# A change to a kernel

A Trainium2 kernel in Tile. Each change is traced through the code before it is run; then its result is given, and at the end why.

## The inputs

From the reference program:

~~~python
D_MODEL = 1024
BATCH = 1
SEQ = 128
DEPTH = 1
DEC_BATCH = 1
DEC_SEQ = 1024
PAST_LEN = 128
GRID_W = 64
HEAD_DIM = 64
ATTN_WIDTH = D_MODEL // 2
N_Q_HEADS = ATTN_WIDTH // HEAD_DIM
N_KV_HEADS = N_Q_HEADS // 4
KV_GROUP = N_Q_HEADS // N_KV_HEADS
AXIS_DIM = HEAD_DIM // 2
ROPE_THETA = 10000.0
ATTN_SCALE = HEAD_DIM ** -0.5
Q_BLOCK = 128
MLSTM_WIDTH = D_MODEL - ATTN_WIDTH
MLSTM_HEADS = 4
MLSTM_DK = MLSTM_WIDTH // MLSTM_HEADS
MLSTM_DV = MLSTM_DK
CHUNK = 128
D_FF = -(-8 * D_MODEL // (3 * 256)) * 256
EPS = 1e-6
F32 = jnp.float32
SPLIT_WIDTHS = [N_Q_HEADS * HEAD_DIM, N_KV_HEADS * HEAD_DIM, N_KV_HEADS * HEAD_DIM,
                MLSTM_WIDTH, MLSTM_WIDTH, MLSTM_WIDTH, MLSTM_WIDTH, 4 * MLSTM_HEADS]
N_IN = sum(SPLIT_WIDTHS)
SPLIT_POINTS = [int(v) for v in np.cumsum(SPLIT_WIDTHS)[:-1]]
kernel_name = 'hybrid_gqa_mlstm_diffusion_step'
_drawn_inputs = setup_inputs
def setup_inputs(seed: int = 0) -> dict:
    key = jax.random.key(seed)
    ks = jax.random.split(key, 24)
    nrm = lambda k, shape, s=1.0: jax.random.normal(k, shape, F32) * s
    base_gate = jnp.array([0.0, 1.0, 0.0, 1.0], F32)[:, None] * jnp.linspace(3.0, 6.0, MLSTM_HEADS, dtype=F32)[None, :]
    return {
        'x_prompt': nrm(ks[0], (BATCH, SEQ, D_MODEL)),
        'x_sample': nrm(ks[1], (DEC_BATCH, DEC_SEQ, D_MODEL)),
        'cache_k': nrm(ks[2], (DEC_BATCH, DEPTH, PAST_LEN, N_KV_HEADS, HEAD_DIM)),
        'cache_v': nrm(ks[3], (DEC_BATCH, DEPTH, PAST_LEN, N_KV_HEADS, HEAD_DIM)),
        'state_C': nrm(ks[4], (DEC_BATCH, DEPTH, 2, MLSTM_HEADS, MLSTM_DK, MLSTM_DV), 0.1),
        'state_n': nrm(ks[5], (DEC_BATCH, DEPTH, 2, MLSTM_HEADS, MLSTM_DK), 0.1),
        'state_m': nrm(ks[6], (DEC_BATCH, DEPTH, 2, MLSTM_HEADS), 0.5),
        'c': nrm(ks[7], (DEC_BATCH, D_MODEL)),
        'c_ctx': nrm(ks[8], (D_MODEL,)),
        'w_ada': nrm(ks[9], (DEPTH, D_MODEL, 6 * D_MODEL), 0.5 * D_MODEL ** -0.5),
        'b_ada': nrm(ks[10], (DEPTH, 6 * D_MODEL), 0.02),
        'norm1_w': 1.0 + nrm(ks[11], (DEPTH, D_MODEL), 0.05),
        'w_in': nrm(ks[12], (DEPTH, D_MODEL, N_IN), D_MODEL ** -0.5),
        'gate_bias': base_gate + nrm(ks[13], (DEPTH, 4, MLSTM_HEADS), 0.1),
        'q_norm_w': 1.0 + nrm(ks[14], (DEPTH, HEAD_DIM), 0.05),
        'k_norm_w': 1.0 + nrm(ks[15], (DEPTH, HEAD_DIM), 0.05),
        'mlstm_norm_w': 1.0 + nrm(ks[16], (DEPTH, MLSTM_WIDTH), 0.05),
        'w_out': nrm(ks[17], (DEPTH, D_MODEL, D_MODEL), D_MODEL ** -0.5),
        'norm2_w': 1.0 + nrm(ks[18], (DEPTH, D_MODEL), 0.05),
        'w_gu': nrm(ks[19], (DEPTH, D_MODEL, 2 * D_FF), D_MODEL ** -0.5),
        'w_down': nrm(ks[20], (DEPTH, D_FF, D_MODEL), D_FF ** -0.5),
        'final_norm_w': 1.0 + nrm(ks[21], (D_MODEL,), 0.05),
    }
def setup_inputs(seed=0):
    import zlib
    import numpy as np
    out = dict(_drawn_inputs(seed))
    spreads = {}
    factors = {'cache_k': 8.0,
     'cache_v': 8.0,
     'state_C': 8.0,
     'state_n': 8.0,
     'state_m': 8.0,
     'q_norm_w': 8.0,
     'mlstm_norm_w': 8.0,
     'norm2_w': 3.832}
    for name, (base, spread) in spreads.items():
        noise = np.random.default_rng([zlib.crc32(name.encode()), seed]).standard_normal(out[name].shape)
        drawn = base * np.exp(spread * noise) if base else spread * noise
        out[name] = __import__('jax').numpy.asarray(drawn.astype(out[name].dtype))
    for name, factor in factors.items():
        out[name] = (out[name] * factor).astype(out[name].dtype)
    return out
~~~

## The kernel

This version passes the check below. Parts that the changes do not touch are left out, as marked.

~~~python
import math
from contextlib import ExitStack
import concourse.bass as bass
import concourse.tile as tile
from concourse import mybir
from concourse._compat import with_exitstack
F32 = mybir.dt.float32
F32R = mybir.dt.float32r
F16 = mybir.dt.float16
BF16 = mybir.dt.bfloat16
I32 = mybir.dt.int32
AF = mybir.ActivationFunctionType
ALU = mybir.AluOpType
AX = mybir.AxisListType
PSUM = bass.MemoryType.PSUM
DRAM = bass.MemoryType.DRAM
P = 128
D = 1024
KD = D // P
NB = 9
NBL = 8
TOK = NB * P
NQ = 8
NKV = 2
HD = 64
NH = 4
N_IN = 2832
D_FF = 2816
NF = D_FF // P
EPS = 1e-6
CB = 3
NCH = NB // CB
CT = CB * P
GROUPS = [(0, 6), (6, 6), (12, 5), (17, 5)]
LAST = [(0, 6), (6, 6), (12, 6), (18, 4)]
PAIRS = [(0, 1), (2, 3), (4,), (5, 6), (7, 8)]
@with_exitstack
def hybrid_step(ctx: ExitStack, tc: tile.TileContext, I: dict, O: dict):
    nc = tc.nc
    mm = nc.tensor.matmul
# ... lines 41 to 43 left out
    dma = nc.sync.dma_start
    uid = [0]
    def nm(s):
        uid[0] += 1
        return f"{s}_{uid[0]}"
    def weave(main, side, n_main, n_side):
        due = 0.0
        for _ in main:
            due += n_side / n_main
            while due >= 1.0:
                next(side, None)
                due -= 1.0
    def emit(gen):
        for _ in gen:
            pass
    def chain(*gens):
        for g in gens:
            yield from g
    def xrow(b):
        if b == 0:
            return I["x_prompt"][0]
        return I["x_sample"][0, (b - 1) * P : b * P, :]
    def yrow(b):
        if b == 0:
            return O["y_prompt"][0]
        return O["y_sample"][0, (b - 1) * P : b * P, :]
    w_ada = I["w_ada"][0]
    w_in = I["w_in"][0]
    w_out = I["w_out"][0]
    w_gu = I["w_gu"][0]
    w_down = I["w_down"][0]
    cp = ctx.enter_context(tc.tile_pool(name="cp", bufs=1))
    wp = ctx.enter_context(tc.tile_pool(name="wp", bufs=1))
    drp = ctx.enter_context(tc.tile_pool(name="drp", bufs=1, space=DRAM))
    pB = ctx.enter_context(tc.tile_pool(name="pB", bufs=4, space=PSUM))
    def bank():
        return pB.tile([P, 512], F32, name=nm("mm"), tag="mm")
    q_d = [drp.tile([P, 512], F32, name=f"q_d{b}") for b in range(NB)]
    hm_d = drp.tile([TOK, 512], F32, name="hm_d")
    g_d = drp.tile([2, 2, D], F32, name="g_d")
    ident = cp.tile([P, P], F32, name="ident")
    dma(ident, I["k_ident"])
    def transpose(out, in_, n=P):
        nc.tensor.transpose(out, in_, ident[:n, :n])
    def bc(ap, axis, shape):
        return ap.unsqueeze(axis).to_broadcast(shape)
    def rsqrt(tp, ss, n, inv):
        v = tp.tile([P, 24], F32, name=nm("rv"), tag="rv", bufs=2)[:, :n]
        y = tp.tile([P, 24], F32, name=nm("ry"), tag="ry", bufs=2)[:, :n]
        t = tp.tile([P, 24], F32, name=nm("rt"), tag="rt", bufs=2)[:, :n]
        h = tp.tile([P, 24], I32, name=nm("rh"), tag="rh", bufs=2)[:, :n]
        dve.tensor_scalar(out=v, in0=ss, scalar1=inv, scalar2=EPS, op0=ALU.mult, op1=ALU.add)
        dve.tensor_scalar(out=h, in0=v.bitcast(I32), scalar1=1, scalar2=None, op0=ALU.logical_shift_right)
        dve.tensor_scalar(out=y.bitcast(I32), in0=h, scalar1=-1, scalar2=0x5F3759DF, op0=ALU.mult, op1=ALU.add)
        for _ in range(3):
            dve.tensor_tensor(out=t, in0=y, in1=y, op=ALU.mult)
            dve.scalar_tensor_tensor(out=t, in0=t, scalar=-0.5, in1=v, op0=ALU.mult, op1=ALU.mult)
            dve.scalar_tensor_tensor(out=y, in0=t, scalar=1.5, in1=y, op0=ALU.add, op1=ALU.mult)
        return y
    def sub(out, full, hi, eng):
        (dve if eng == "dve" else pool).tensor_tensor(out=out, in0=full, in1=hi, op=ALU.subtract)
    lo_count = [0]
    def load_piece(srcs, shape, dve_every=3):
        a, b = shape
        n = a * b
        def view(t):
            return t[:, :n].rearrange("p (a b) -> p a b", b=b)
        raw = wp.tile([P, 1024], F32, name=nm("raw"), tag="raw", bufs=2)
        hi = wp.tile([P, 1024], F32R, name=nm("whi"), tag="whi", bufs=5)
        lo = wp.tile([P, 1024], F32R, name=nm("wlo"), tag="wlo", bufs=5)
        for part, ap_ in srcs:
            dma(part(view(raw)), ap_)
        nc.scalar.copy(hi[:, :n], raw[:, :n])
        lo_count[0] += 1
        sub(lo[:, :n], raw[:, :n], hi[:, :n].bitcast(F32), "dve" if lo_count[0] % dve_every == 0 else "pool")
        return view(hi), view(lo)
    full_view = lambda v: v
    scale1 = cp.tile([P, KD, 2], F32, name="scale1")
    shift1 = cp.tile([P, KD, 2], F32, name="shift1")
    scale2 = cp.tile([P, KD, 2], F32, name="scale2")
    shift2 = cp.tile([P, KD, 2], F32, name="shift2")
    sil = cp.tile([P, KD, 2], F32, name="sil")
    bcol = cp.tile([P, 48], F32, name="bcol")
    ncol = cp.tile([P, 16], F32, name="ncol")
    vsc = cp.tile([P, 4], F32, name="vsc")
    es_a = ExitStack()
    pA = es_a.enter_context(tc.tile_pool(name="pA", bufs=4, space=PSUM))
    def bankA():
        return pA.tile([P, 512], F32, name=nm("wi"), tag="wi")
    es1 = ExitStack()
    gp = es1.enter_context(tc.tile_pool(name="gp", bufs=1))
    QT = gp.tile([P, 4, P], F32, name="QT")
    NM3 = gp.tile([P, 2, P], BF16, name="NM3")
    decb = gp.tile([P, P], F32, name="decb")
    maskb = gp.tile([P, 2, P], BF16, name="maskb")
    identb = gp.tile([P, P], BF16, name="identb")
    selb = gp.tile([P, 36], BF16, name="selb")
    es0 = ExitStack()
    p0 = es0.enter_context(tc.tile_pool(name="p0", bufs=1))
    es_w = ExitStack()
    awp = es_w.enter_context(tc.tile_pool(name="awp", bufs=1, side="right"))
    crow = p0.tile([16, P], F32, name="crow")
    nc.scalar.dma_start(crow[0:8, :], I["c_ctx"].rearrange("(k p) -> k p", p=P))
    nc.scalar.dma_start(crow[8:16, :], I["c"][0].rearrange("(k p) -> k p", p=P))
    brow = p0.tile([48, P], F32, name="brow")
    nc.scalar.dma_start(brow, I["b_ada"][0].rearrange("(k p) -> k p", p=P))
    nrow = p0.tile([16, P], F32, name="nrow")
# ... lines 151 to 153 left out
    for n in range(2):
        for k in range(KD):
            aw = awp.tile([P, D], F32, name=f"aw0_{n}_{k}")
# ... lines 157 to 159 left out
    for b in range(NB):
        x_t = p0.tile([P, D], F32, name=f"x{b}")
        dma(x_t, xrow(b))
        xs.append(x_t)
    ps = bank()
    transpose(ps[:, 0:16], crow, 16)
    cT = p0.tile([P, 16], F32, name="cT")
    dve.tensor_copy(cT, ps[:, 0:16])
    ps = bank()
# ... lines 169 to 172 left out
    thc = p0.tile([P, 16], F32, name="thc")
# ... lines 174 to 178 left out
    def cols_from_rows(out, n, j, r2):
        ps = bank()
        for k in range(4):
            transpose(ps[:, 2 * k : 2 * k + 2], r2[:, k * P : (k + 1) * P], 2)
        dve.tensor_tensor(out=out[:, 4 * j : 4 * j + 4, :], in0=ps[:, 0:8].rearrange("p (k c) -> p k c", c=2),
                          in1=bc(bcol[:, n * KD + 4 * j : n * KD + 4 * j + 4], 2, [P, 4, 2]), op=ALU.add)
    def finish_scale(out, w0):
        dve.tensor_scalar(out=out, in0=out, scalar1=1.0, scalar2=None, op0=ALU.add)
        dve.tensor_tensor(out=out, in0=out, in1=bc(ncol[:, w0 : w0 + KD], 2, [P, KD, 2]), op=ALU.mult)
    for n, out in ((0, shift1), (1, scale1)):
        banks = [bankA(), bankA()]
        for k in range(KD):
            for j in range(2):
                mm(banks[j][0:2, :], sil[:, k, :], ada_w[n][k][:, j * 512 : (j + 1) * 512], start=(k == 0), stop=(k == KD - 1))
        for j in range(2):
            r2 = p0.tile([2, 512], F32, name=nm("r20"), tag="r20", bufs=2)
            dve.tensor_copy(r2, banks[j][0:2, :])
            cols_from_rows(out, n, j, r2)
    finish_scale(scale1, 0)
    es_w.close()
    es_h = ExitStack()
    hp = es_h.enter_context(tc.tile_pool(name="hp", bufs=1, side="right"))
    hTh = [hp.tile([P, KD, CT], F32R, name=f"hTh{c}") for c in range(NCH)]
    hTl = [hp.tile([P, KD, CT], F32R, name=f"hTl{c}") for c in range(NCH)]
    kvp = es_h.enter_context(tc.tile_pool(name="kvp", bufs=1, side="right"))
    kall = kvp.tile([P, 10, NKV, HD], F32, name="kall")
    vall = kvp.tile([P, 10, NKV, HD], F32, name="vall")
    G = kvp.tile([P, 2, P], F32, name="G")
    gbias = kvp.tile([P, 16], F32, name="gbias")
    for c in range(NCH):
        ssx = p0.tile([P, CB], F32, name=f"ssx{c}")
        for i in range(CB):
            jk = p0.tile([P, D], BF16, name=nm("jk"), tag="jk", bufs=2)
            act(jk, xs[c * CB + i], AF.Square, accum_out=ssx[:, i : i + 1])
        rs = rsqrt(p0, ssx, CB, 1.0 / D)
        for i in range(CB):
            b = c * CB + i
            cnd = 0 if b == 0 else 1
            act(xs[b], xs[b], AF.Copy, scale=rs[:, i : i + 1])
            for half in range(2):
# ... lines 219 to 222 left out
                full = p0.tile([P, 4, P], F32, name=nm("full"), tag="full", bufs=3)
# ... lines 224 to 236 left out
    ones2 = cp.tile([P, 2, 2], F32R, name="ones2")
    onesf = cp.tile([P, 2, 2], F32, name="onesf")
# ... lines 239 to 242 left out
    def ada_rest(adp):
        def a2(dt=F32):
            return adp.tile([P, 512], dt, name=nm("a2"), tag="a2", bufs=5)
        for n in (2, 3, 4, 5):
            for j in range(2):
                accs = [adp.tile([P, 512], F32, name=nm("acc"), tag=f"acc{c}", bufs=1) for c in range(2)]
# ... lines 249 to 272 left out
                if n in (3, 4):
                    dve.tensor_copy(r2, ps[0:2, :])
                    cols_from_rows(shift2 if n == 3 else scale2, n, j, r2)
                else:
                    b2 = a2()[0:2, :]
                    dma(b2, I["b_ada"][0:1, lo : lo + 512].to_broadcast([2, 512]))
                    dve.tensor_tensor(out=r2, in0=ps[0:2, :], in1=b2, op=ALU.add)
                    if n == 5:
                        dve.tensor_scalar(out=r2, in0=r2, scalar1=0.5, scalar2=None, op0=ALU.mult)
                    dma(g_d[0 if n == 2 else 1, :, j * 512 : (j + 1) * 512], r2)
            if n == 4:
                finish_scale(scale2, KD)
            yield
    def linear_tok(pieces, c0, n, evac):
        for grp in PAIRS:
            banks = [bankA() for _ in grp]
            for k in range(KD):
                wh, wl = pieces[k // 2]
                for ps, b in zip(banks, grp):
                    c, i = divmod(b, CB)
                    sl = slice(i * P, (i + 1) * P)
                    ah, al = hTh[c][:, k, sl], hTl[c][:, k, sl]
                    mm(ps[:, :n], ah, wh[:, k % 2, c0 : c0 + n], start=(k == 0), stop=False)
                    mm(ps[:, :n], ah, wl[:, k % 2, c0 : c0 + n], start=False, stop=False)
                    mm(ps[:, :n], al, wh[:, k % 2, c0 : c0 + n], start=False, stop=(k == KD - 1))
                yield
            for ps, b in zip(banks, grp):
                evac(b, ps)
    dma(kall[:, 8], I["cache_k"][0, 0])
# ... lines 302 to 307 left out
        rows = w_in[2 * j * P : (2 * j + 2) * P, :].rearrange("(a p) n -> p a n", p=P)
# ... lines 309 to 312 left out
    def evac_kvg(b, ps):
        bi = 9 if b == 0 else b - 1
        nc.scalar.copy(kall[:, bi], ps[:, 0:128].rearrange("p (h d) -> p h d", d=HD))
        nc.scalar.copy(vall[:, bi], ps[:, 128:256].rearrange("p (h d) -> p h d", d=HD))
        dve.tensor_tensor(
            out=Gv[:, :, :, 4 * b : 4 * b + 4],
            in0=ps[:, 256:272].rearrange("p (d t h) -> p d t h", d=2, t=2),
            in1=gbias.rearrange("p (d t h) -> p d t h", d=2, t=2), op=ALU.add)
    emit(linear_tok(kvg, 0, 272, evac_kvg))
    def gate_work(mlp):
        def g1(name, dt=F32, rows=P):
            return mlp.tile([P, P + 1], dt, name=name, tag="cs", bufs=18)[0:rows, 0:P]
# ... lines 325 to 337 left out
        ps = bank()
# ... lines 339 to 366 left out
        for _ in range(10):
            yield
        ps = bank()
# ... lines 370 to 380 left out
        def blk(t, d, lo, hi):
            return t[:, d * 64 + 4 * lo : d * 64 + 4 * hi]
        def blkh(t, d, h):
            v = t[:, d * 64 : d * 64 + 36].rearrange("p (b h) -> p b h", h=4)[:, 1:9, h]
            return v if d == 0 else v[:, ::-1]
# ... lines 386 to 402 left out
        for _ in range(8):
            yield
        ps = bank()
# ... lines 406 to 414 left out
        NM = g1("NM")
# ... lines 416 to 429 left out
        for _ in range(6):
            yield
        ps = bank()
# ... lines 433 to 435 left out
        yield
    def square_pieces(src):
        return [load_piece([(full_view, src[2 * j * P : (2 * j + 2) * P, :].rearrange("(a p) n -> p a n", p=P))], (2, 512))
                for j in range(4)]
    def norm_rope(qp, cc, ss, x, nb, nh, w, rb):
        skip = nb - (rb[1] - rb[0])
        n = nb * nh
        sq = qp.tile([P, 1024], F32, name=nm("nr0"), tag="nr0", bufs=1)[:, 0 : n * HD].rearrange("p (h d) -> p h d", d=HD)
        xf = x.rearrange("p b h d -> p (b h) d")
        act(sq, xf, AF.Square)
        ssum = qp.tile([P, 20], F32, name=nm("nrs"), tag="nrs", bufs=2)[:, :n]
# ... lines 447 to 452 left out
        t2 = qp.tile([P, 1024], F32, name=nm("nr1"), tag="nr0", bufs=1)[:, 0 : n * HD].rearrange("p (b h d) -> p b h d", b=nb, d=HD)
# ... lines 454 to 466 left out
    def k_work(qp, cc, ss, kw):
# ... lines 468 to 474 left out
        qone = qp.tile([1, P], F32, name="qone")
        dve.memset(qone, 1.0)
        vm = qp.tile([P, 4], F32, name="vm")
        dve.tensor_reduce(out=vm[:, 0:1], in_=vall, axis=AX.XYZ, op=ALU.max, apply_absolute_value=True)
        for _ in range(3):
            yield
        ps = bank()
        transpose(ps[0:1, 0:P], vm[:, 0:1])
        v1 = qp.tile([1, 4], F32, name="v1")
        dve.tensor_reduce(out=v1[:, 0:1], in_=ps[0:1, 0:P], axis=AX.X, op=ALU.max)
        dve.tensor_scalar(out=v1[:, 0:1], in0=v1[:, 0:1], scalar1=2.0 ** -80, scalar2=None, op0=ALU.max)
        dve.tensor_scalar(out=v1[:, 1:2].bitcast(I32), in0=v1[:, 0:1].bitcast(I32), scalar1=0x7F800000, scalar2=None, op0=ALU.bitwise_and)
        dve.tensor_scalar(out=v1[:, 2:3].bitcast(I32), in0=v1[:, 1:2].bitcast(I32), scalar1=-1, scalar2=268 * 2 ** 23, op0=ALU.mult, op1=ALU.add)
        dve.tensor_scalar(out=v1[:, 3:4], in0=v1[:, 1:2], scalar1=2.0 ** -28, scalar2=None, op0=ALU.mult)
        for _ in range(4):
            yield
        ps = bank()
        mm(ps[:, 0:2], qone, v1[:, 2:4], start=True, stop=True)
        dve.tensor_copy(vsc[:, 0:2], ps[:, 0:2])
        yield
    def evac_q(qp, cc, ss, qw):
        held = {}
        def evac(b, ps):
            grp = next(g for g in PAIRS if b in g)
            if b == grp[0]:
                held["t"] = qp.tile([P, 2, NQ, HD], F32, name=nm("qraw"), tag="qraw", bufs=2)
            qr = held["t"]
            nc.scalar.copy(qr[:, b - grp[0]], ps.rearrange("p (h d) -> p h d", d=HD))
            if b == grp[-1]:
                nb = len(grp)
                norm_rope(qp, cc, ss, qr[:, 0:nb], nb, NQ, qw, (max(grp[0], 1) - 1, grp[-1]))
                for i, bb in enumerate(grp):
                    dma(q_d[bb], qr[:, i].rearrange("p h d -> p (h d)"))
        return evac
    mlp = es1.enter_context(tc.tile_pool(name="mlp", bufs=1))
    mwh = mlp.tile([P, 512], F32, name="mwh")
    dma(mwh, I["mlstm_norm_w"][0:1, :].to_broadcast([P, 512]))
    dve.tensor_scalar(out=mwh, in0=mwh, scalar1=0.5, scalar2=None, op0=ALU.mult)
    def qcol(i, d, b, h):
        c = d * 64 + b * 4 + h
        return QT[:, i, c : c + 1]
    MB = 9
    def head_pieces(h):
        pieces = []
        for j in range(4):
            rows = w_in[2 * j * P : (2 * j + 2) * P, 768:2816].rearrange("(a p) (t g n) -> p a t g n", p=P, t=4, g=NH)
            pieces.append(load_piece(
                [((lambda v, a=a: v[:, a, :].rearrange("p (t n) -> p t n", t=4)), rows[:, a, :, h, :]) for a in range(2)],
                (2, 512)))
        return pieces
    def head_project(h, st):
        pieces = head_pieces(h)
        st["q"] = [None] * NCH
        st["b"] = [None] * NB
        def evac(b, ps):
            kt = mlp.tile([P, P], F32, name=nm("kt"), tag="kt", bufs=MB)
            act(kt, ps[:, 0:P], AF.Copy, scale=P ** -0.5)
            va = mlp.tile([P, P + 1], F32, name=nm("va"), tag="va", bufs=MB)
            dve.tensor_copy(va[:, 0:P], ps[:, P : 2 * P])
            pool.memset(va[:, P : P + 1], 1.0)
            th = mlp.tile([P, P], F32, name=nm("th"), tag="th", bufs=2)
            act(th, ps[:, 2 * P : 3 * P], AF.Tanh, scale=0.5)
            so = mlp.tile([P, P], F32, name=nm("so"), tag="so", bufs=MB)
            dve.scalar_tensor_tensor(out=so, in0=th, scalar=1.0, in1=mwh[:, h * P : (h + 1) * P], op0=ALU.add, op1=ALU.mult)
            pt = bank()
            transpose(pt[:, 0:P], kt)
            kT = mlp.tile([P, P], F32, name=nm("kT"), tag="kT", bufs=MB)
            nc.scalar.copy(kT, pt[:, 0:P])
            st["b"][b] = (kT, kt, va, so)
        def q_group(cs):
# ... lines 545 to 552 left out
            for ps, c in zip(banks, cs):
                qT = mlp.tile([P, CT], F32, name=nm("qT"), tag="qTm", bufs=2 * NCH)
# ... lines 555 to 559 left out
    def head_mlstm(h, st):
        blocks = st["b"]
        states = {}
        for d in range(2):
            order = list(range(1, NB)) if d == 0 else list(range(NBL, 0, -1))
            c0 = mlp.tile([P, P + 1], F32, name=nm("cs"), tag="cs", bufs=18)
# ... lines 566 to 568 left out
            def weighted(b):
                wv = mlp.tile([P, P + 1], F32, name=nm("wv"), tag="wv", bufs=2)
                pool.tensor_scalar(out=wv, in0=blocks[b][2], scalar1=qcol(1, d, b, h), scalar2=None, op0=ALU.mult)
                return wv
# ... lines 573 to 575 left out
            for j, b in enumerate(seq):
# ... lines 577 to 581 left out
                cn = mlp.tile([P, P + 1], F32, name=nm("cs"), tag="cs", bufs=18)
# ... lines 583 to 592 left out
        hm = mlp.tile([P, NB, P], F32, name=nm("hm"), tag="hm", bufs=1)
        ssh = mlp.tile([P, NB], F32, name=nm("ssh"), tag="ssh", bufs=1)
        def weights(b):
# ... lines 596 to 601 left out
            dt = mlp.tile([P, 2, P], F32, name=nm("dt"), tag="dt", bufs=2)
            for d in range(2):
                act(dt[:, d], pd[:, (d + 1) * P : (d + 2) * P], AF.Exp, bias=qcol(0, d, b, h))
            sd = mlp.tile([P, 2, P], F32, name=nm("sd"), tag="sd", bufs=2)
# ... lines 606 to 609 left out
        for b in range(NB):
            qTb, sd = ahead.pop(0)
            _, _, va, so = blocks[b]
            nu = mlp.tile([P, 2, P + 1], F32, name=nm("nu"), tag="nu", bufs=2)
# ... lines 614 to 616 left out
            if b > 0:
# ... lines 618 to 620 left out
                it = mlp.tile([P, 2, P + 1], F32, name=nm("it"), tag="it", bufs=1)
# ... lines 622 to 632 left out
            dn = mlp.tile([P, 2], F32, name=nm("dn"), tag="dn", bufs=3)
# ... lines 634 to 641 left out
            jk = mlp.tile([P, P], BF16, name=nm("jkh"), tag="jkh", bufs=1)
# ... lines 643 to 649 left out
    def beside(*sides):
        due = [0.0] * len(sides)
        while True:
            for i, (g, rate) in enumerate(sides):
                due[i] += rate
                while due[i] >= 1.0:
                    next(g, None)
                    due[i] -= 1.0
            yield
    es_r = ExitStack()
    ada = ada_rest(es_r.enter_context(tc.tile_pool(name="adp", bufs=1, side="right")))
# ... lines 661 to 664 left out
    scan = head_mlstm(0, sts[0])
    weave(head_project(1, sts[1]), beside((scan, 1.1), (ada, 0.4)), 56, 56)
    emit(scan)
    scan = head_mlstm(1, sts[1])
# ... lines 669 to 672 left out
    es_r = ExitStack()
    qp = es_r.enter_context(tc.tile_pool(name="qp", bufs=1, side="right"))
    cc = qp.tile([P, NBL, HD], F32, name="cc")
    ss = qp.tile([P, NBL, HD], F32, name="ss")
    dma(cc, I["k_cos"].rearrange("(b p) d -> p b d", p=P))
    dma(ss, I["k_sin"].rearrange("(b p) d -> p b d", p=P))
    qw = qp.tile([P, HD], F32, name="qw")
    kw = qp.tile([P, HD], F32, name="kw")
    dma(qw, I["q_norm_w"][0:1, :].to_broadcast([P, HD]))
    dma(kw, I["k_norm_w"][0:1, :].to_broadcast([P, HD]))
    kwork = k_work(qp, cc, ss, kw)
    scan = head_mlstm(2, sts[2])
    weave(head_project(3, sts[3]), beside((scan, 1.1), (kwork, 0.3)), 56, 56)
    emit(scan)
    emit(kwork)
    scan = head_mlstm(3, sts[3])
    qlin = linear_tok(square_pieces(w_in[:, 0:512]), 0, 512, evac_q(qp, cc, ss, qw))
    weave((next(qlin, None) for _ in range(24)), scan, 24, 60)
    emit(scan)
    es1.close()
    ap = ctx.enter_context(tc.tile_pool(name="ap", bufs=1))
    kst = ap.tile([P, 4, NB * P], F32R, name="kst")
    kctx = ap.tile([P, 4, P], F32R, name="kctx")
    vs = ap.tile([P, 10, NKV, 2, HD], F16, name="vs")
    def kv_prep():
        for grp in ((9,), (0, 1, 2, 3), (4, 5, 6, 7), (8,)):
            n = len(grp) * P
            ps = bank()
            for j, i in enumerate(grp):
                transpose(ps[:, j * P : (j + 1) * P], kall[:, i].rearrange("p h d -> p (h d)"))
            dst = kctx if grp[0] == 9 else kst[:, :, grp[0] * P : grp[0] * P + n]
            for kv in range(NKV):
                own = slice(64 * kv, 64 * kv + 64)
                far = slice(64 - 64 * kv, 128 - 64 * kv)
                src = ps[own, 0:n]
                hi = dst[own, 3 * kv, :]
                nc.scalar.copy(hi, src)
                nc.scalar.copy(dst[far, kv + 1, :], src)
                sub(dst[far, 3 * kv, :], src, hi.bitcast(F32), "dve")
                sub(dst[own, kv + 1, :], src, hi.bitcast(F32), "dve")
            yield
        for i0 in (0, 5):
            v = vall[:, i0 : i0 + 5]
            dve.tensor_scalar(out=v, in0=v, scalar1=vsc[:, 0:1], scalar2=None, op0=ALU.mult)
            dve.tensor_copy(vs[:, i0 : i0 + 5, :, 0], v)
            sub(vs[:, i0 : i0 + 5, :, 1], v, vs[:, i0 : i0 + 5, :, 0], "dve")
        yield
    kvw = kv_prep()
    weave(qlin, kvw, 16, 5)
    emit(kvw)
    es_r.close()
    es_h.close()
    es_a.close()
    ap2 = ctx.enter_context(tc.tile_pool(name="ap2", bufs=1, side="right"))
    pS = ctx.enter_context(tc.tile_pool(name="pS", bufs=4, space=PSUM))
    def attention(c, oT):
        late = []
        for i in range(CB):
            b = c * CB + i
            nk = 1 if b == 0 else NB
            qr = ap.tile([P, NQ, HD], F32, name=nm("qr"), tag="qr", bufs=1)
            dma(qr.rearrange("p h d -> p (h d)"), q_d[b])
            qT = ap.tile([P, NQ, P], F32R, name=nm("qT"), tag="qT", bufs=1)
            flat = qr.rearrange("p h d -> p (h d)")
            ps = bank()
            for j in range(4):
                transpose(ps[:, j * P : (j + 1) * P], flat[:, j * P : (j + 1) * P])
            psv = ps.rearrange("p (j x) -> p j x", j=4)
            qv = qT.rearrange("p (j g) x -> p j g x", g=2)
            for g in range(2):
                own = slice(64 * g, 64 * g + 64)
                far = slice(64 - 64 * g, 128 - 64 * g)
                nc.scalar.copy(qv[own, :, g, :], psv[own])
                sub(qv[far, :, g, :], psv[own], qv[own, :, g, :].bitcast(F32), "dve")
            yield
            for h in range(NQ):
                kv = h // 4
                if h % 2 == 0:
                    phT = ap2.tile([P, 2, NB, P], F16, name=nm("phT"), tag="phT", bufs=2)
                    plT = ap2.tile([P, 2, NB, P], F16, name=nm("plT"), tag="plT", bufs=2)
                pr = ap2.tile([P, 3, CT], F32, name=nm("pr"), tag="pr", bufs=2)
                ph = ap2.tile([P, 3, CT], F16, name=nm("ph"), tag="ph", bufs=2)
                pl = ap2.tile([P, 3, CT], F16, name=nm("pl"), tag="pl", bufs=2)
                st = ap.tile([P, 12], F32, name=nm("st"), tag="st", bufs=4)
                if b == 0:
                    prv, phv, plv = pr[:, 0:1, 0:P], ph[:, 0:1, 0:P], pl[:, 0:1, 0:P]
                    parts, w, keys = 1, P, kctx
                else:
                    prv, phv, plv = pr, ph, pl
                    parts, w, keys = 3, CT, kst
                Ss = []
                for n in range(parts):
                    S = pS.tile([P, 512], F32, name=nm("S"), tag="S")
# ... lines 766 to 789 left out
                if h % 2 == 1:
                    def values(phT=phT, plT=plT, kv=kv, nk=nk, b=b, i=i, j=h // 2):
# ... lines 792 to 797 left out
                        ol = ap2.tile([64, 256], F32, name=nm("ol"), tag="ol", bufs=1)
                        act(ol, po[64:128, 0:256], AF.Copy, scale=vsc[64:128, 1:2])
                        for g in range(2):
                            dve.scalar_tensor_tensor(out=oT[64 * g : 64 * g + 64, j, i * P : (i + 1) * P],
                                                     in0=po[0:64, g * P : (g + 1) * P], scalar=vsc[0:64, 1:2],
                                                     in1=ol[:, g * P : (g + 1) * P], op0=ALU.mult, op1=ALU.add)
                    late.append(values)
        late.pop()()
        yield
    def new_oT():
        return ap2.tile([P, 4, CT], F32, name=nm("oT"), tag="oT", bufs=1)
    oT = new_oT()
    emit(attention(0, oT))
    fp = ctx.enter_context(tc.tile_pool(name="fp", bufs=1, side="right"))
    def a_tiles():
        return (fp.tile([P, KD, CT], F32R, name=nm("aTh"), tag="aTh", bufs=1),
                fp.tile([P, KD, CT], F32R, name=nm("aTl"), tag="aTl", bufs=1))
    def gate_bc(idx, c, n):
        cs = slice(n * 512, (n + 1) * 512)
        gl = fp.tile([P, 512], F32, name=nm("gl"), tag="gl", bufs=1)
        dma(gl, g_d[idx, 1:2, cs].to_broadcast([P, 512]))
        if c > 0:
            return lambda b: gl
        gx = fp.tile([P, 512], F32, name=nm("gx"), tag="gx", bufs=1)
        dma(gx, g_d[idx, 0:1, cs].to_broadcast([P, 512]))
        return lambda b: gx if b == 0 else gl
    def t2():
        return fp.tile([P, 512], F32, name=nm("t2"), tag="t2", bufs=4)
    def add_gated(x1, ps, g, n):
        cs = slice(n * 512, (n + 1) * 512)
        t = t2()
        dve.tensor_tensor(out=t, in0=ps, in1=g, op=ALU.mult)
        dve.tensor_tensor(out=x1[:, cs], in0=x1[:, cs], in1=t, op=ALU.add)
    def mix_tiles(c, oT, a):
        th, tl = a_tiles()
        a["mix"] = (th, tl)
        nc.scalar.copy(th[:, 0:4, :], oT)
        sub(tl[:, 0:4, :], oT, th[:, 0:4, :].bitcast(F32), "dve")
        yield
        for i in range(CB):
            b = c * CB + i
            hm = t2()
            dma(hm, hm_d[b * P : (b + 1) * P, :])
            ps = bank()
            for j in range(4):
                transpose(ps[:, j * P : (j + 1) * P], hm[:, j * P : (j + 1) * P])
            psv = ps.rearrange("p (j x) -> p j x", j=4)
            oh = th[:, 4:8, i * P : (i + 1) * P]
            nc.scalar.copy(oh, psv)
            sub(tl[:, 4:8, i * P : (i + 1) * P], psv, oh.bitcast(F32), "dve")
            yield
    def three_blocks(lhs, pieces, nk, done):
        for grp in ((0,), (1, 2)):
            banks = [bank() for _ in grp]
            for k in range(nk):
                wh, wl = pieces[k // 2]
                for ps, i in zip(banks, grp):
                    ah, al = lhs(k, i)
                    mm(ps, ah, wh[:, k % 2, :], start=(k == 0), stop=False)
                    mm(ps, ah, wl[:, k % 2, :], start=False, stop=False)
                    mm(ps, al, wh[:, k % 2, :], start=False, stop=(k == nk - 1))
                if k % 2 == 1:
                    yield
            for ps, i in zip(banks, grp):
                done(i, ps)
    def out_proj(c, a):
        th, tl = a["mix"]
        x1 = a["x1"] = []
        for i in range(CB):
            xt = fp.tile([P, D], F32, name=nm("x1"), tag="x1", bufs=6)
            dma(xt, xrow(c * CB + i))
            x1.append(xt)
        for n in range(2):
            g = gate_bc(0, c, n)
            pieces = square_pieces(w_out[:, n * 512 : (n + 1) * 512])
            yield from three_blocks(
                lambda k, i: (th[:, k, i * P : (i + 1) * P], tl[:, k, i * P : (i + 1) * P]),
                pieces, KD, lambda i, ps: add_gated(x1[i], ps, g(c * CB + i), n))
    def stats(x1, i):
        s1 = fp.tile([P, 1], F32, name=nm("s1"), tag="s1", bufs=3)
        jk = fp.tile([P, D], BF16, name=nm("jk"), tag="t2", bufs=4)
        act(jk, x1[i], AF.Square, accum_out=s1)
        return rsqrt(fp, s1, 1, 1.0 / D)
    def norm2(c, a):
        x1 = a["x1"]
        th, tl = a_tiles()
        a["h2"] = (th, tl)
        rs = [stats(x1, i) for i in range(CB)]
        yield
        for i in range(CB):
            b = c * CB + i
            cnd = 0 if b == 0 else 1
            for half in range(2):
                y = t2()
                act(y, x1[i][:, half * 512 : (half + 1) * 512], AF.Copy, scale=rs[i])
                ps = bank()
                for j in range(4):
                    transpose(ps[:, j * P : (j + 1) * P], y[:, j * P : (j + 1) * P])
                full = t2().rearrange("p (j x) -> p j x", j=4)
                for j in range(4):
                    k = half * 4 + j
                    dve.tensor_scalar(
                        out=full[:, j, :], in0=ps[:, j * P : (j + 1) * P],
                        scalar1=scale2[:, k, cnd : cnd + 1], scalar2=shift2[:, k, cnd : cnd + 1],
                        op0=ALU.mult, op1=ALU.add)
                oh = th[:, half * 4 : half * 4 + 4, i * P : (i + 1) * P]
                nc.scalar.copy(oh, full)
                sub(tl[:, half * 4 : half * 4 + 4, i * P : (i + 1) * P], full, oh.bitcast(F32), "dve")
                yield
    def gate_up(a, f0, nf):
        th, tl = a["h2"]
        acts = a["act"] = []
        for f in range(f0, f0 + nf):
            pg, pu = bank(), bank()
            for off, ps in ((0, pg), (D_FF, pu)):
                src = w_gu[:, off + f * P : off + (f + 1) * P].rearrange("(k p) n -> p k n", p=P)
                wh, wl = load_piece([(full_view, src)], (KD, P))
                for k in range(KD):
                    mm(ps[:, 0:CT], wh[:, k, :], th[:, k, :], start=(k == 0), stop=False)
                    mm(ps[:, 0:CT], wh[:, k, :], tl[:, k, :], start=False, stop=False)
                    mm(ps[:, 0:CT], wl[:, k, :], th[:, k, :], start=False, stop=(k == KD - 1))
                yield
            tn = fp.tile([P, CT], F32, name=nm("tn"), tag="tn", bufs=2)
            act(tn, pg[:, 0:CT], AF.Tanh, scale=0.5)
            dve.scalar_tensor_tensor(out=tn, in0=tn, scalar=1.0, in1=pu[:, 0:CT], op0=ALU.add, op1=ALU.mult)
            dve.tensor_tensor(out=tn, in0=tn, in1=pg[:, 0:CT], op=ALU.mult)
            ah = fp.tile([P, CT], F32R, name=nm("ah"), tag="ah", bufs=6)
            al = fp.tile([P, CT], F32R, name=nm("al"), tag="al", bufs=6)
            nc.scalar.copy(ah, tn)
            sub(al, tn, ah.bitcast(F32), "pool")
            acts.append((ah, al))
    def down(c, a, f0, nf, n):
        g = gate_bc(1, c, n)
        acts = a["act"]
        pieces = []
        for j in range(0, nf, 2):
            m = min(2, nf - j)
            rows = w_down[(f0 + j) * P : (f0 + j + m) * P, n * 512 : (n + 1) * 512].rearrange("(a p) n -> p a n", p=P)
            pieces.append(load_piece([(full_view, rows)], (m, 512)))
        yield from three_blocks(
            lambda k, i: (acts[k][0][:, i * P : (i + 1) * P], acts[k][1][:, i * P : (i + 1) * P]),
            pieces, nf, lambda i, ps: add_gated(a["x1"][i], ps, g(c * CB + i), n))
    def finish(c, a):
        x1 = a["x1"]
        fw = []
        for n in range(2):
            fw.append(fp.tile([P, 512], F32, name=nm("fw"), tag=("gl", "gx")[n], bufs=1))
            dma(fw[n], I["final_norm_w"][n * 512 : (n + 1) * 512].rearrange("(o n) -> o n", o=1).to_broadcast([P, 512]))
        for i in range(CB):
            r = stats(x1, i)
            for n in range(2):
                v = x1[i][:, n * 512 : (n + 1) * 512]
                dve.scalar_tensor_tensor(out=v, in0=v, scalar=r, in1=fw[n], op0=ALU.mult, op1=ALU.mult)
            dma(yrow(c * CB + i), x1[i])
            yield
    def down_last(c, a, f0, nf):
        gs, ws = [], []
        for n in range(2):
# ... lines 956 to 960 left out
            gl = fp.tile([P, 512], F32, name=nm("gl"), tag=("gl", "gx")[n], bufs=1)
            dma(gl, g_d[1, 1:2, n * 512 : (n + 1) * 512].to_broadcast([P, 512]))
            gs.append(gl)
        for i in range(CB):
            sl = slice(i * P, (i + 1) * P)
            for n in range(2):
                ps = bank()
                for k in range(nf):
                    wh, wl = ws[n][k // 2]
                    ah, al = a["act"][k][0][:, sl], a["act"][k][1][:, sl]
                    mm(ps, ah, wh[:, k % 2, :], start=(k == 0), stop=False)
                    mm(ps, ah, wl[:, k % 2, :], start=False, stop=False)
                    mm(ps, al, wh[:, k % 2, :], start=False, stop=(k == nf - 1))
                cs = slice(n * 512, (n + 1) * 512)
                t = t2()
                dve.tensor_tensor(out=t, in0=ps, in1=gs[n], op=ALU.mult)
                dve.tensor_tensor(out=a["x1"][i][:, cs], in0=a["x1"][i][:, cs], in1=t, op=ALU.add)
            yield
    cur = {}
    emit(mix_tiles(0, oT, cur))
    oT = new_oT()
    att = attention(1, oT)
    weave(out_proj(0, cur), att, 12, 4)
    weave(norm2(0, cur), att, 7, 4)
    for c in range(NCH):
        main = chain(*[chain(gate_up(cur, f0, nf), down(c, cur, f0, nf, 0), down(c, cur, f0, nf, 1)) for f0, nf in GROUPS[:-1]],
                     gate_up(cur, *GROUPS[-1]))
        f0, nf = GROUPS[-1]
        if c + 1 < NCH:
            weave(main, att, 70, 42)
            emit(att)
            nxt = {}
            mix = mix_tiles(c + 1, oT, nxt)
            weave(down(c, cur, f0, nf, 0), mix, 6, 6)
            emit(mix)
            emit(out_proj(c + 1, nxt))
            n2 = norm2(c + 1, nxt)
            weave(down(c, cur, f0, nf, 1), n2, 6, 7)
            emit(n2)
            emit(finish(c, cur))
            if c + 2 < NCH:
                oT = new_oT()
                att = attention(c + 2, oT)
            cur = nxt
        else:
            for f0, nf in LAST[:-1]:
                emit(chain(gate_up(cur, f0, nf), down(c, cur, f0, nf, 0), down(c, cur, f0, nf, 1)))
            emit(gate_up(cur, *LAST[-1]))
            fin = finish(c, cur)
            for _ in down_last(c, cur, *LAST[-1]):
                next(fin, None)
TC_OPTS = dict(schedule_with_timeline_sim=True)
_INS = ["x_prompt", "x_sample", "cache_k", "cache_v", "state_C", "state_n", "state_m", "c", "c_ctx",
        "w_ada", "b_ada", "norm1_w", "w_in", "gate_bias", "q_norm_w", "k_norm_w", "mlstm_norm_w",
        "w_out", "norm2_w", "w_gu", "w_down", "final_norm_w"]
_OUTS = [("y_prompt", (1, 128, 1024)), ("y_sample", (1, 1024, 1024)), ("new_cache_k", (1, 1, 128, 2, 64)),
# ... lines 1017 to 1026 left out
    inv = np.power(f(10000.0), -np.arange(0, 32, 2, dtype=f) / f(32)).astype(f)
# ... lines 1028 to 1036 left out
def kernel(**inputs):
# ... lines 1038 to 1044 left out
    for name, a in host.items():
        a = _np.ascontiguousarray(a)
        arrays[f"in_{name}_dram"] = a
        ins[name] = nc.dram_tensor(f"in_{name}_dram", a.shape, mybir.dt.from_np(a.dtype), kind="ExternalInput").ap()
    for name, shape in _OUTS:
        outs[name] = nc.dram_tensor(f"out_{name}_dram", shape, F32, kind="ExternalOutput").ap()
# ... lines 1051 to 1055 left out
~~~

## The check

Each version is built for the chip and then run in the instruction-level simulator with its race detector on. The run must end, and the outputs must be finite and agree with the reference within bounds. A version can fail by a data race, a semaphore race, a deadlock, NaN or inf, wrong values, a read of memory that it has not written, or a refusal by the build. The simulator fills memory that was never written with NaN and refuses most reads of bytes that still belong to an earlier tile. Tile gives a tile its slot at its first write; tiles of one tag take their slots in the order in which the code first writes them, while other ready work may be reordered; a deadlock over slots is found when the kernel is built.

## Change 1, to the kernel above

~~~diff
--- before.py
+++ after.py
@@ -31,9 +31,11 @@
 CB = 3
 NCH = NB // CB
 CT = CB * P
-GROUPS = [(0, 6), (6, 6), (12, 5), (17, 5)]
-LAST = [(0, 6), (6, 6), (12, 6), (18, 4)]
+GROUPS = [(0, 4), (4, 4), (8, 4), (12, 5), (17, 5)]
+LAST = [(0, 5), (5, 5), (10, 4), (14, 4), (18, 4)]
 PAIRS = [(0, 1), (2, 3), (4,), (5, 6), (7, 8)]
+QFIRST = [(0, 1), (2, 3)]
+QREST = [(4,), (5,), (6,), (7,), (8,)]
 @with_exitstack
 def hybrid_step(ctx: ExitStack, tc: tile.TileContext, I: dict, O: dict):
     nc = tc.nc
@@ -87,11 +89,11 @@
         nc.tensor.transpose(out, in_, ident[:n, :n])
     def bc(ap, axis, shape):
         return ap.unsqueeze(axis).to_broadcast(shape)
-    def rsqrt(tp, ss, n, inv):
-        v = tp.tile([P, 24], F32, name=nm("rv"), tag="rv", bufs=2)[:, :n]
-        y = tp.tile([P, 24], F32, name=nm("ry"), tag="ry", bufs=2)[:, :n]
-        t = tp.tile([P, 24], F32, name=nm("rt"), tag="rt", bufs=2)[:, :n]
-        h = tp.tile([P, 24], I32, name=nm("rh"), tag="rh", bufs=2)[:, :n]
+    def rsqrt(tp, ss, n, inv, cap=24):
+        v = tp.tile([P, cap], F32, name=nm("rv"), tag="rv", bufs=2)[:, :n]
+        y = tp.tile([P, cap], F32, name=nm("ry"), tag="ry", bufs=2)[:, :n]
+        t = tp.tile([P, cap], F32, name=nm("rt"), tag="rt", bufs=2)[:, :n]
+        h = tp.tile([P, cap], I32, name=nm("rh"), tag="rh", bufs=2)[:, :n]
         dve.tensor_scalar(out=v, in0=ss, scalar1=inv, scalar2=EPS, op0=ALU.mult, op1=ALU.add)
         dve.tensor_scalar(out=h, in0=v.bitcast(I32), scalar1=1, scalar2=None, op0=ALU.logical_shift_right)
         dve.tensor_scalar(out=y.bitcast(I32), in0=h, scalar1=-1, scalar2=0x5F3759DF, op0=ALU.mult, op1=ALU.add)
@@ -196,10 +198,10 @@
             cols_from_rows(out, n, j, r2)
     finish_scale(scale1, 0)
     es_w.close()
+    hp = ctx.enter_context(tc.tile_pool(name="hp", bufs=1, side="right"))
+    hTh = [hp.tile([P, KD, CT], F32R, name=f"hTh{c}", tag=f"b{2 * c}") for c in range(NCH)]
+    hTl = [hp.tile([P, KD, CT], F32R, name=f"hTl{c}", tag=f"b{2 * c + 1}") for c in range(NCH)]
     es_h = ExitStack()
-    hp = es_h.enter_context(tc.tile_pool(name="hp", bufs=1, side="right"))
-    hTh = [hp.tile([P, KD, CT], F32R, name=f"hTh{c}") for c in range(NCH)]
-    hTl = [hp.tile([P, KD, CT], F32R, name=f"hTl{c}") for c in range(NCH)]
     kvp = es_h.enter_context(tc.tile_pool(name="kvp", bufs=1, side="right"))
     kall = kvp.tile([P, 10, NKV, HD], F32, name="kall")
     vall = kvp.tile([P, 10, NKV, HD], F32, name="vall")
@@ -283,9 +285,9 @@
             if n == 4:
                 finish_scale(scale2, KD)
             yield
-    def linear_tok(pieces, c0, n, evac):
-        for grp in PAIRS:
-            banks = [bankA() for _ in grp]
+    def linear_tok(pieces, c0, n, evac, groups=PAIRS, new=bankA):
+        for grp in groups:
+            banks = [new() for _ in grp]
             for k in range(KD):
                 wh, wl = pieces[k // 2]
                 for ps, b in zip(banks, grp):
@@ -495,7 +497,7 @@
     def evac_q(qp, cc, ss, qw):
         held = {}
         def evac(b, ps):
-            grp = next(g for g in PAIRS if b in g)
+            grp = next(g for g in QFIRST + QREST if b in g)
             if b == grp[0]:
                 held["t"] = qp.tile([P, 2, NQ, HD], F32, name=nm("qraw"), tag="qraw", bufs=2)
             qr = held["t"]
@@ -686,11 +688,15 @@
     emit(scan)
     emit(kwork)
     scan = head_mlstm(3, sts[3])
-    qlin = linear_tok(square_pieces(w_in[:, 0:512]), 0, 512, evac_q(qp, cc, ss, qw))
-    weave((next(qlin, None) for _ in range(24)), scan, 24, 60)
+    w_q = square_pieces(w_in[:, 0:512])
+    ev_q = evac_q(qp, cc, ss, qw)
+    weave(linear_tok(w_q, 0, 512, ev_q, QFIRST), scan, 16, 66)
     emit(scan)
     es1.close()
+    es_a.close()
     ap = ctx.enter_context(tc.tile_pool(name="ap", bufs=1))
+    ap2 = ctx.enter_context(tc.tile_pool(name="ap2", bufs=1))
+    pS = ctx.enter_context(tc.tile_pool(name="pS", bufs=4, space=PSUM))
     kst = ap.tile([P, 4, NB * P], F32R, name="kst")
     kctx = ap.tile([P, 4, P], F32R, name="kctx")
     vs = ap.tile([P, 10, NKV, 2, HD], F16, name="vs")
@@ -717,14 +723,6 @@
             dve.tensor_copy(vs[:, i0 : i0 + 5, :, 0], v)
             sub(vs[:, i0 : i0 + 5, :, 1], v, vs[:, i0 : i0 + 5, :, 0], "dve")
         yield
-    kvw = kv_prep()
-    weave(qlin, kvw, 16, 5)
-    emit(kvw)
-    es_r.close()
-    es_h.close()
-    es_a.close()
-    ap2 = ctx.enter_context(tc.tile_pool(name="ap2", bufs=1, side="right"))
-    pS = ctx.enter_context(tc.tile_pool(name="pS", bufs=4, space=PSUM))
     def attention(c, oT):
         late = []
         for i in range(CB):
@@ -748,8 +746,8 @@
             for h in range(NQ):
                 kv = h // 4
                 if h % 2 == 0:
-                    phT = ap2.tile([P, 2, NB, P], F16, name=nm("phT"), tag="phT", bufs=2)
-                    plT = ap2.tile([P, 2, NB, P], F16, name=nm("plT"), tag="plT", bufs=2)
+                    pT = hp.tile([P, 2, 2, NB, P], F16, name=nm("pT"), tag=f"b{h // 2 % 2}")
+                    phT, plT = pT[:, 0], pT[:, 1]
                 pr = ap2.tile([P, 3, CT], F32, name=nm("pr"), tag="pr", bufs=2)
                 ph = ap2.tile([P, 3, CT], F16, name=nm("ph"), tag="ph", bufs=2)
                 pl = ap2.tile([P, 3, CT], F16, name=nm("pl"), tag="pl", bufs=2)
@@ -807,11 +805,19 @@
     def new_oT():
         return ap2.tile([P, 4, CT], F32, name=nm("oT"), tag="oT", bufs=1)
     oT = new_oT()
-    emit(attention(0, oT))
+    att = attention(0, oT)
+    weave(linear_tok(w_q, 0, 512, ev_q, QREST, bank), chain(kv_prep(), att), 40, 24)
+    es_r.close()
+    es_h.close()
     fp = ctx.enter_context(tc.tile_pool(name="fp", bufs=1, side="right"))
     def a_tiles():
-        return (fp.tile([P, KD, CT], F32R, name=nm("aTh"), tag="aTh", bufs=1),
-                fp.tile([P, KD, CT], F32R, name=nm("aTl"), tag="aTl", bufs=1))
+        return (hp.tile([P, KD, CT], F32R, name=nm("aTh"), tag="b2"),
+                hp.tile([P, KD, CT], F32R, name=nm("aTl"), tag="b3"))
+    def new_x1(c):
+        x1 = hp.tile([P, CB, D], F32, name=nm("x1"), tag=f"b{4 + c % 2}")
+        for i in range(CB):
+            dma(x1[:, i, :], xrow(c * CB + i))
+        return [x1[:, i, :] for i in range(CB)]
     def gate_bc(idx, c, n):
         cs = slice(n * 512, (n + 1) * 512)
         gl = fp.tile([P, 512], F32, name=nm("gl"), tag="gl", bufs=1)
@@ -828,12 +834,11 @@
         t = t2()
         dve.tensor_tensor(out=t, in0=ps, in1=g, op=ALU.mult)
         dve.tensor_tensor(out=x1[:, cs], in0=x1[:, cs], in1=t, op=ALU.add)
-    def mix_tiles(c, oT, a):
-        th, tl = a_tiles()
-        a["mix"] = (th, tl)
-        nc.scalar.copy(th[:, 0:4, :], oT)
-        sub(tl[:, 0:4, :], oT, th[:, 0:4, :].bitcast(F32), "dve")
+    def mix_attn(oT, th, tl):
+        nc.scalar.copy(th, oT)
+        sub(tl, oT, th.bitcast(F32), "dve")
         yield
+    def mix_mlstm(c, th, tl):
         for i in range(CB):
             b = c * CB + i
             hm = t2()
@@ -842,9 +847,9 @@
             for j in range(4):
                 transpose(ps[:, j * P : (j + 1) * P], hm[:, j * P : (j + 1) * P])
             psv = ps.rearrange("p (j x) -> p j x", j=4)
-            oh = th[:, 4:8, i * P : (i + 1) * P]
+            oh = th[:, :, i * P : (i + 1) * P]
             nc.scalar.copy(oh, psv)
-            sub(tl[:, 4:8, i * P : (i + 1) * P], psv, oh.bitcast(F32), "dve")
+            sub(tl[:, :, i * P : (i + 1) * P], psv, oh.bitcast(F32), "dve")
             yield
     def three_blocks(lhs, pieces, nk, done):
         for grp in ((0,), (1, 2)):
@@ -860,24 +865,23 @@
                     yield
             for ps, i in zip(banks, grp):
                 done(i, ps)
-    def out_proj(c, a):
-        th, tl = a["mix"]
-        x1 = a["x1"] = []
-        for i in range(CB):
-            xt = fp.tile([P, D], F32, name=nm("x1"), tag="x1", bufs=6)
-            dma(xt, xrow(c * CB + i))
-            x1.append(xt)
+    def out_half(half, jobs):
         for n in range(2):
-            g = gate_bc(0, c, n)
-            pieces = square_pieces(w_out[:, n * 512 : (n + 1) * 512])
-            yield from three_blocks(
-                lambda k, i: (th[:, k, i * P : (i + 1) * P], tl[:, k, i * P : (i + 1) * P]),
-                pieces, KD, lambda i, ps: add_gated(x1[i], ps, g(c * CB + i), n))
+            gs = [gate_bc(0, c, n) for c, _, _, _ in jobs[:1]]
+            pieces = []
+            for j in range(2):
+                r0 = half * 512 + 2 * j * P
+                rows = w_out[r0 : r0 + 2 * P, n * 512 : (n + 1) * 512].rearrange("(a p) n -> p a n", p=P)
+                pieces.append(load_piece([(full_view, rows)], (2, 512)))
+            for c, x1, th, tl in jobs:
+                yield from three_blocks(
+                    lambda k, i: (th[:, k, i * P : (i + 1) * P], tl[:, k, i * P : (i + 1) * P]),
+                    pieces, 4, lambda i, ps: add_gated(x1[i], ps, gs[0](c * CB + i), n))
     def stats(x1, i):
         s1 = fp.tile([P, 1], F32, name=nm("s1"), tag="s1", bufs=3)
         jk = fp.tile([P, D], BF16, name=nm("jk"), tag="t2", bufs=4)
         act(jk, x1[i], AF.Square, accum_out=s1)
-        return rsqrt(fp, s1, 1, 1.0 / D)
+        return rsqrt(fp, s1, 1, 1.0 / D, 1)
     def norm2(c, a):
         x1 = a["x1"]
         th, tl = a_tiles()
@@ -921,8 +925,8 @@
             act(tn, pg[:, 0:CT], AF.Tanh, scale=0.5)
             dve.scalar_tensor_tensor(out=tn, in0=tn, scalar=1.0, in1=pu[:, 0:CT], op0=ALU.add, op1=ALU.mult)
             dve.tensor_tensor(out=tn, in0=tn, in1=pg[:, 0:CT], op=ALU.mult)
-            ah = fp.tile([P, CT], F32R, name=nm("ah"), tag="ah", bufs=6)
-            al = fp.tile([P, CT], F32R, name=nm("al"), tag="al", bufs=6)
+            ah = fp.tile([P, CT], F32R, name=nm("ah"), tag="ah", bufs=5)
+            al = fp.tile([P, CT], F32R, name=nm("al"), tag="al", bufs=5)
             nc.scalar.copy(ah, tn)
             sub(al, tn, ah.bitcast(F32), "pool")
             acts.append((ah, al))
@@ -976,32 +980,53 @@
                 dve.tensor_tensor(out=t, in0=ps, in1=gs[n], op=ALU.mult)
                 dve.tensor_tensor(out=a["x1"][i][:, cs], in0=a["x1"][i][:, cs], in1=t, op=ALU.add)
             yield
-    cur = {}
-    emit(mix_tiles(0, oT, cur))
+    def prefill(xa, xb):
+        th, tl = a_tiles()
+        yield from mix_mlstm(0, th[:, 0:4], tl[:, 0:4])
+        yield from mix_mlstm(1, th[:, 4:8], tl[:, 4:8])
+        yield from out_half(1, [(0, xa, th[:, 0:4], tl[:, 0:4]), (1, xb, th[:, 4:8], tl[:, 4:8])])
+    def attn_half(c, x1, oT):
+        th, tl = a_tiles()
+        yield from mix_attn(oT, th[:, 0:4], tl[:, 0:4])
+        yield from out_half(0, [(c, x1, th[:, 0:4], tl[:, 0:4])])
+    cur, nxt = {}, {}
+    cur["x1"], nxt["x1"] = new_x1(0), new_x1(1)
+    weave(prefill(cur["x1"], nxt["x1"]), att, 22, 24)
+    emit(att)
+    oT0, oT = oT, None
+    first = attn_half(0, cur["x1"], oT0)
+    next(first)
     oT = new_oT()
     att = attention(1, oT)
-    weave(out_proj(0, cur), att, 12, 4)
+    weave(first, att, 8, 4)
     weave(norm2(0, cur), att, 7, 4)
     for c in range(NCH):
-        main = chain(*[chain(gate_up(cur, f0, nf), down(c, cur, f0, nf, 0), down(c, cur, f0, nf, 1)) for f0, nf in GROUPS[:-1]],
-                     gate_up(cur, *GROUPS[-1]))
-        f0, nf = GROUPS[-1]
         if c + 1 < NCH:
-            weave(main, att, 70, 42)
+            weave(chain(*[chain(gate_up(cur, f0, nf), down(c, cur, f0, nf, 0), down(c, cur, f0, nf, 1)) for f0, nf in GROUPS[:-1]],
+                        gate_up(cur, *GROUPS[-1])), att, 76, 44)
             emit(att)
-            nxt = {}
-            mix = mix_tiles(c + 1, oT, nxt)
-            weave(down(c, cur, f0, nf, 0), mix, 6, 6)
-            emit(mix)
-            emit(out_proj(c + 1, nxt))
+            f0, nf = GROUPS[-1]
+            if c == 1:
+                th, tl = a_tiles()
+                mix = chain(mix_attn(oT, th[:, 0:4], tl[:, 0:4]), mix_mlstm(2, th[:, 4:8], tl[:, 4:8]))
+                weave(down(c, cur, f0, nf, 0), mix, 4, 4)
+                emit(mix)
+                emit(out_half(0, [(2, nxt["x1"], th[:, 0:4], tl[:, 0:4])]))
+                emit(out_half(1, [(2, nxt["x1"], th[:, 4:8], tl[:, 4:8])]))
+            else:
+                half = attn_half(c + 1, nxt["x1"], oT)
+                weave(down(c, cur, f0, nf, 0), half, 4, 1)
+                emit(half)
             n2 = norm2(c + 1, nxt)
-            weave(down(c, cur, f0, nf, 1), n2, 6, 7)
+            weave(down(c, cur, f0, nf, 1), n2, 4, 7)
             emit(n2)
             emit(finish(c, cur))
             if c + 2 < NCH:
                 oT = new_oT()
                 att = attention(c + 2, oT)
-            cur = nxt
+                cur, nxt = nxt, {"x1": new_x1(c + 2)}
+            else:
+                cur = nxt
         else:
             for f0, nf in LAST[:-1]:
                 emit(chain(gate_up(cur, f0, nf), down(c, cur, f0, nf, 0), down(c, cur, f0, nf, 1)))
~~~

### Trace

1. The diff, in order.
 - `GROUPS`/`LAST` are resplit, with at most 5 tiles per group. `QFIRST` and `QREST` are new.
 - `rsqrt` gains `cap`.
 - `hp` moves to `ctx`, with tags b0..b5 on hTh/hTl. `es_h` keeps `kvp` only.
 - `linear_tok` takes `groups` and `new`. `evac_q` looks groups up in the new lists.
 - The q projection is split. `es_a` closes early. `ap2` moves left and `pS` opens early.
 - `kv_prep` and attention 0 are woven with QREST.
 - phT/plT become halves of `pT` in b0/b1.
 - aTh/aTl go to b2/b3, and x1 becomes one tile in b4/b5.
 - `mix_tiles` and `out_proj` are split into halves.
 - ah/al drop to 5 buffers.
 - The driver is rewritten with `prefill` and `attn_half`.

2. Coverage of q. QFIRST holds 0..3 and QREST 4..8, so all nine blocks appear once. For (4,), …, (8,), `nb = 1` and the rotation range is (b-1, b), giving skip 0. For (0,1) it is (0,1), giving skip 1. For (2,3) it is (1,3). These match the old formula. `attention(0)` reads `q_d[0..2]`, which QFIRST emits earlier. `attention(1)` starts after QREST is exhausted. Every q_d has its writer emitted first.

3. Could `pT` overwrite a live hT? b0 and b1 hold hTh[0] and hTl[0], blocks 0..2. Their last readers are the QFIRST groups; QREST starts at block 4, hT[1]. The first pT write is emitted after `emit(scan)`, so the release is ordered before it. Size: 2*2*9*128*2 = 9216 B in a slot of 8*384*4 = 12288 B. Pairs alternate b0, b1, b0, b1 over four pairs per block, so the next block resumes at b0. That is the two-deep rotation phT had. The `values` body and the lines that pop it are partly left out; the views keep shape [P,2,NB,P].

4. b2/b3 over time: hT[1], the prefill tiles, `attn_half(0)`, `norm2(0)`, the half tiles for c=1, `norm2(1)`, the c=2 mix, `norm2(2)`. Does any new set precede the last read of the old? QREST is exhausted before `prefill`. `prefill` is the main of its weave, hence finished before `next(first)`. `first` finishes before `norm2(0)`. In c=0, `weave(down(...,0), half, 4, 1)` comes after `gate_up(cur, *GROUPS[-1])` has emitted its last h2 read. Writing order equals creation order everywhere.

5. b4/b5: `new_x1(0)` and `new_x1(1)` follow QREST, so hT[2] is done. `new_x1(2)` takes b4 after `emit(finish(0, cur))`, whose output DMA must release first. Tile tracks that release. At c=1, `nxt["x1"]` is that tile, and `cur = nxt` carries it to c=2. This closes.

6. Arithmetic of the split. In `out_half`, r0 = 0 or 256 for half 0, and 512 or 768 for half 1. `pieces[k // 2]` with k 0..3 uses two pieces. Rows 0..511 meet oT and rows 512..1023 meet hm, as before. Contributions: c=0 gets prefill plus `first`; c=1 gets prefill plus half; c=2 gets both halves at c==1 of the loop. None is doubled. The gate closure comes from jobs[0], c=0: block 0 takes gx, and blocks 3..5 of job 1 take gl. The late-bound `x1, th, tl, c` are used within the same loop trip through `yield from`.

7. The single `gl` slot: could a side request it while the main holds it? In `weave(down(c,...,0), half, 4, 1)`, due reaches 1.0 only at the fourth yield. That one step runs `mix_attn` alone, and `gate_bc` of `out_half` runs in `emit(half)`, after down. Down with nf=5 yields at k=1,3 for two groups, 4 in all. Attention, mix and norm2 ask for no gl. No cycle arises.

8. Weight and ah slots. The four w_q pieces stay live across `emit(scan)`; neither `kv_prep` nor printed attention code loads pieces, and there are five slots. Groups hold at most 5 ah/al pairs, equal to bufs. Both downs are emitted before the next `gate_up`, so a fifth slot always frees. LAST's tail is still (18,4).

9. `oT` has one slot. `next(first)` emits the copy and subtraction reading oT0 before `new_oT()` is written by attention 1. In the loop, `emit(half)` or `mix` precedes the next `new_oT`.

10. PSUM. `es1` and `es_a` close after the scan, so pB 4 + pS 4 = 8 banks. QREST holds one pB bank while attention and kv_prep use the other three; the old `three_blocks` already held two for its (1,2) group. The Trainium skill's PSUM page says same bank and quadrant accesses must be ordered; each tile here is a whole bank, so the new overlap uses distinct banks. kv_prep takes its 5 yields within the 24 steps, before attention's first step, so kst, kctx and vs precede their reads.

11. Space, with about 208 KiB usable, as the SBUF page of the Trainium skill gives it. Common: cp 1184, wp 49152, ap 18432+2048+5120+2048+4096+256 = 32000, ap2 9216+4608+4608+1024+6144 = 25600, hp 6*12288 = 73728; sum 181664.
 - Overlap phase: kvp 5120+5120+1024+64 = 11328; printed qp 4608+4096+192+512+64+8192+768 = 18432. Total 211424, spare about 1,400.
 - Tail phase: fp gl+gx 4096, t2 8192, s1 96, rsqrt at cap 1 256, tn 3072, ah+al 15360 = 31072. Total 212736, spare about 100. With cap 24 it would be 512 larger and not fit, which explains `cap`.
 - Left-out tiles in norm_rope, k_work, attention or down_last could alter either sum; the printed lines fit.

12. Stack order. Right side: hp, kvp, qp; `es_r` closes, then `es_h`, then fp opens above hp. Left side: ap, then ap2 after gp and mlp are gone. Both are last-in first-out.

13. One x1 tile for three blocks: does the tail tie up? `finish`'s fw shares gl/gx with down_last's `gs`, and is created after i=0. Its write must wait for the i=2 multiplications by `gs`, so the i=0 scaling must be able to move later. The three blocks are disjoint slices `x1[:, i, :]`, so adds for i=1,2 touch no bytes of block 0. Overlap tracking by bytes leaves them independent; a whole-tile rule would close a cycle. The code already relies on slices of one tile being accessed independently, but shows no certain proof. This remains a residual risk.

14. Operand legality: slices of F32R tiles such as `th[:, 0:4]` feed the same copy, subtraction and matmul forms. `rsqrt` with n=1, cap=1 yields [P,1] scalars. No new engine meets PSUM.

15. Weighing: no certain fault appears. The riskiest new access is pT over hT[0], closed by QREST starting at block 4. Remaining doubts are the margin of about 100 B and the merged x1 tile in the tail. The forecast is a pass.

Verdict before the run: it passes the check (chance of passing: 77 in 100).

### Result

The version read memory that it had not written, or went out of bounds.

~~~text
RuntimeError: Attempt to read data for sbuf tensor oT_1207_5174 (id: 1003) accessed memory that's potentially conflicting with
  - x6_157 (line 163, id: 46)
  - x7_159 (line 163, id: 47)
  - so_916_4083 (line 539, id: 792)
  - va_920_4091 (line 534, id: 795)
~~~

## Trying a fix

The message says a read of oT_1207 met bytes still belonging to x6, x7 (line 163), so_916 (line 539) and va_920 (line 534): part of `oT` was never written. By its number this is likely attention 0's tile, read first by `mix_attn`. The change passes `chain(kv_prep(), att)` to `weave` as an unnamed generator. After about 24 side steps, five of them `kv_prep`'s, that chain is suspended inside `yield from` on `att`. When `weave` returns, its last reference goes, Python closes it, and the close passes down into `att`. Later `next(side, None)` and `emit(att)` then do nothing, so the remaining heads and `late` calls are never emitted. A repair can keep the chain alive and resume through it. The other chains are either exhausted or named until emitted.

~~~diff
--- before.py
+++ after.py
@@ -806,6 +806,6 @@
         return ap2.tile([P, 4, CT], F32, name=nm("oT"), tag="oT", bufs=1)
     oT = new_oT()
-    att = attention(0, oT)
-    weave(linear_tok(w_q, 0, 512, ev_q, QREST, bank), chain(kv_prep(), att), 40, 24)
+    att = chain(kv_prep(), attention(0, oT))
+    weave(linear_tok(w_q, 0, 512, ev_q, QREST, bank), att, 40, 24)
     es_r.close()
     es_h.close()
~~~

With `att` naming the chain, it survives the first `weave`; the weave with `prefill` continues it and `emit(att)` would run any rest of it, so every slice of `oT` is written before `next(first)` reads it. No tile shape or pool changes, and the failing version already got through the build, merged x1 tail included. New risk: the rest of attention 0 now really overlaps `prefill`, sharing four pB banks, and values past the old stop are untested. A pass is likely. Chance of passing: 88 in 100.

The patched version passed the check.

The pass confirms that attention 0 is emitted to its end once `att` names the chain; the patched version was not run on a chip. The patch cures the fault, adds no order, and gives up neither an overlap nor a part of the change. No other printed call drops a suspended chain whose inner generator is used again. The message does not say that the tile was attention 0's; the pass bears that reading out, because the patch changes only how attention 0 is kept and resumed.

## Why change 1 failed

The rule is Python's generator delegation, neither a page nor the message: closing a generator suspended in `yield from g` also closes `g`, even where another name still refers to it. The repair's pass bears this out.

A chip would be harmed (not run): the program lacks the remaining attention work, so the copy would take stale bytes.

In the passing kernel attention 0 ran under `emit(attention(0, oT))`, with no wrapper to drop.

The trace in hindsight. Step 10 is where the fault was passed. It worked on this very call ("kv_prep takes its 5 yields within the 24 steps, before attention's first step") and stopped at the order of the first steps. It never asked what becomes of `att` once the temporary `chain` is dropped. Step 9 then assumed `oT0` complete, checking only that its readers precede the next `new_oT()`, not that its writers were all emitted.

The printed code showed it: at most 24 − 5 = 19 steps for attention, a later `weave(prefill(...), att, 22, 24)` and `emit(att)` that need the same generator alive, and `yield from g` inside an unnamed wrapper. The lines that hold attention's yields within its loop over heads are left out, so that it has more than 19 steps follows from the step budgets and the failed read, not from a printed count.

Step 15's "no certain fault appears" is therefore false, and it ranked the wrong risks first. Step 13's doubt about the merged `x1` tile is no fault under the check: the patched version keeps that tile and passes. The byte sums of step 11 recount correctly, and the patched version fits too.

To carry over. When a change hands a generator that is used again later to a wrapper built on `yield from`, and the wrapper may be dropped unfinished, check whether its closing also ends the inner generator. Then count whether every writer of the tile read next was emitted.
